# A change to a kernel

A Trainium2 kernel in Tile. Each change is traced through the code before it is run; then its result is given, and at the end why.

## The inputs

From the reference program:

~~~python
D_MODEL = 1024
BATCH = 1
SEQ = 1024
DEPTH = 1
N_MIXERS = 2
EPS = 1e-6
PLE_DIM = 256
SSD_EXPAND = 2
SSD_D_INNER = SSD_EXPAND * D_MODEL
SSD_HEAD_DIM = 64
SSD_N_HEADS = SSD_D_INNER // SSD_HEAD_DIM
SSD_N_GROUPS = 4
SSD_D_STATE = 128
SSD_CONV = 4
SSD_CHUNK = 128
SSD_CONV_DIM = SSD_D_INNER + 2 * SSD_N_GROUPS * SSD_D_STATE
SSD_IN_DIM = SSD_D_INNER + SSD_CONV_DIM + SSD_N_HEADS
SB_HEAD_DIM = 128
SB_N_HEADS = D_MODEL // SB_HEAD_DIM
SB_Q_BLOCK = 128
MOE_GROUPS = 8
MOE_EXPERTS_PER_GROUP = 8
MOE_EXPERTS = MOE_GROUPS * MOE_EXPERTS_PER_GROUP
MOE_TOP_K = 2
MOE_D_FF = 512
MOE_ROW_BLOCK = 128
N_SSD_LAYERS = (DEPTH + N_MIXERS - 1) // N_MIXERS
N_SB_LAYERS = DEPTH // N_MIXERS
kernel_name = "hybrid_ssd_stickbreaking_hmoe"
~~~

The reference program's inputs, by name, type and shape:

~~~text
x: float32 [1, 1024, 1024]
p: float32 [1, 1, 1024, 256]
ssd_norm: float32 [1, 1024]
ssd_w_in: float32 [1, 1024, 5152]
ssd_conv_w: float32 [1, 4, 3072]
ssd_conv_b: float32 [1, 3072]
ssd_dt_bias: float32 [1, 32]
ssd_a_log: float32 [1, 32]
ssd_d: float32 [1, 32]
ssd_gnorm: float32 [1, 2048]
ssd_w_out: float32 [1, 2048, 1024]
sb_norm: float32 [0, 1024]
sb_w_qkv: float32 [0, 1024, 3072]
sb_w_o: float32 [0, 1024, 1024]
moe_norm: float32 [1, 1024]
moe_w_rg: float32 [1, 1024, 8]
moe_b_rg: float32 [1, 8]
moe_w_re: float32 [1, 1024, 64]
moe_b_re: float32 [1, 64]
moe_w_gate: float32 [1, 64, 1024, 512]
moe_w_up: float32 [1, 64, 1024, 512]
moe_w_down: float32 [1, 64, 512, 1024]
ple_norm: float32 [1, 1024]
ple_w_gate: float32 [1, 1024, 1024]
ple_b_gate: float32 [1, 1024]
ple_w_proj: float32 [1, 256, 1024]
final_norm: float32 [1024]
~~~

## The kernel

This version passes the check below.

~~~python
import math
from contextlib import ExitStack
import concourse.bass as bass
import concourse.tile as tile
from concourse import mybir
F32 = mybir.dt.float32
F32R = mybir.dt.float32r
BF = mybir.dt.bfloat16
I32 = mybir.dt.int32
U32 = mybir.dt.uint32
AF = mybir.ActivationFunctionType
OP = mybir.AluOpType
PSUM = bass.MemoryType.PSUM
DRAM = bass.MemoryType.DRAM
T, D = 1024, 1024
DI, NH, HD, NG, NS, Q = 2048, 32, 64, 4, 128, 128
NCH = T // Q
KD = D // 128
HT, HC = T // 2, NCH // 2
EPS = 1e-6
NE, NGR, EPG, FF = 64, 8, 8, 512
CAP, GCAP = 64, 256
PD = 256
NOROW = 1.0e6
RING = 7
def bcast_rows(ap, n, off, width, extra=None):
    return bass.AP(tensor=ap.tensor, offset=ap.offset + off, ap=[[0, n]] + (extra or []) + [[1, width]])
def r_(ap):
    return ap.bitcast(F32)
class K:
    def __init__(self, tc, a, out):
        self.tc, self.nc, self.a, self.out = tc, tc.nc, a, out
        self.ctx = ExitStack()
    def pool(self, name, bufs=1, space=None, stack=None, **kw):
        if space is not None:
            kw["space"] = space
        return (stack or self.ctx).enter_context(self.tc.tile_pool(name=name, bufs=bufs, **kw))
    def rsqrt(self, out, ssq, n, tmp):
        nc = self.nc
        a, s, r = tmp
        nc.vector.tensor_scalar(a, ssq, 1.0 / n, EPS, op0=OP.mult, op1=OP.add)
        nc.scalar.activation(s, a, AF.Sqrt)
        nc.vector.reciprocal(r, s)
        nc.vector.tensor_mul(s, r, r)
        nc.vector.tensor_mul(s, s, a)
        nc.vector.tensor_scalar(s, s, -0.5, 1.5, op0=OP.mult, op1=OP.add)
        nc.vector.tensor_mul(out, r, s)
    def split(self, dst_h, dst_l, src):
        self.nc.scalar.activation(dst_h, src, AF.Copy)
        self.nc.vector.tensor_sub(dst_l, src, r_(dst_h))
    def consts(self):
        nc = self.nc
        c = self.c = self.pool("consts")
        jp = c.tile([128, 128], F32, name="jp")
        nc.gpsimd.iota(jp, pattern=[[1, 128]], base=0, channel_multiplier=-1,
                       allow_small_or_imprecise_dtypes=True)
        self.ident = c.tile([128, 128], F32, name="ident")
        nc.vector.tensor_scalar(self.ident, jp, 0.0, None, op0=OP.is_equal)
        self.tri = c.tile([128, 128], F32, name="tri")
        nc.vector.tensor_scalar(self.tri, jp, 0.0, None, op0=OP.is_ge)
        self.jp = jp
        self.ones = c.tile([128, 1], F32, name="ones")
        nc.vector.memset(self.ones, 1.0)
        self.iota = c.tile([128, 512], F32, name="iota")
        nc.gpsimd.iota(self.iota, pattern=[[1, 512]], base=0, channel_multiplier=0,
                       allow_small_or_imprecise_dtypes=True)
        self.tris = c.tile([128, 128], BF, name="tris")
        nc.vector.tensor_scalar(self.tris, jp, 0.0, None, op0=OP.is_gt)
        self.onesb = c.tile([128, 128], BF, name="onesb")
        nc.vector.memset(self.onesb, 1.0)
        self.flag = c.tile([1, 4], I32, name="flag")
        self.gd = c.tile([128, 8, NE], F32, name="gd")
    def ssd(self, st):
        nc, tc, a = self.nc, self.tc, self.a
        self.yn = self.pool("yn_d", space=DRAM).tile([DI, T], F32, name="yn")
        acd = self.pool("ac_d", space=DRAM).tile([NH, T], F32, name="acd")
        kw = dict(stack=st, reuse_waits="tile")
        vec = self.pool("vec", **kw)
        convw = vec.tile([128, 24, 4], F32, name="convw")
        convb = vec.tile([128, 24], F32, name="convb")
        gn = vec.tile([128, 16], F32, name="gn")
        dsk = vec.tile([128, 16], F32, name="dsk")
        db = vec.tile([128, NH], F32, name="db")
        al = vec.tile([128, NH], F32, name="al")
        wd = vec.tile([128, KD, NH], F32, name="wd")
        wdh = vec.tile([128, KD, NH], F32R, name="wdh")
        wdl = vec.tile([128, KD, NH], F32R, name="wdl")
        g_bc = vec.tile([128, D], F32, name="g_bc")
        carry = vec.tile([128, 24, 3], F32, name="carry")
        stc = [vec.tile([128, 8, HD], F32, name=f"stc{g}") for g in range(NG)]
        wk = self.pool("wk", 2, **kw)
        xbcp = self.pool("xbc", 14, **kw)
        zp = self.pool("zp", 8, **kw)
        rawp = self.pool("raw", 3, **kw)
        wraw = self.pool("wraw", 3, **kw)
        wsp = self.pool("wsp", 2, **kw)
        xTp = self.pool("xT", 1, **kw)
        w_in = a["w_in"].rearrange("(k p) c -> p k c", p=128)
        nc.sync.dma_start(g_bc, bcast_rows(a["ssd_norm"], 128, 0, D))
        def small_loads():
            nc.sync.dma_start(wd, w_in[:, :, 2 * DI + 1024:2 * DI + 1024 + NH])
            for t_, n in ((convw, "convw"), (convb, "convb"), (gn, "gnorm"), (dsk, "dskip")):
                nc.scalar.dma_start(t_, a[n])
            nc.scalar.dma_start(db, bcast_rows(a["dt_bias"], 128, 0, NH))
            nc.scalar.dma_start(al, bcast_rows(a["a_log"], 128, 0, NH))
            nc.scalar.activation(al, al, AF.Exp)
            self.split(wdh, wdl, wd)
        def x_half(hf):
            xh = xTp.tile([128, KD, HT], F32R, name="xh")
            xl = xTp.tile([128, KD, HT], F32R, name="xl")
            for i in range(HC):
                t = hf * HC + i
                xt = wk.tile([128, D], F32, name="ac")
                nc.sync.dma_start(xt, a["x"][t * 128:(t + 1) * 128, :])
                xs = wk.tile([128, D], F32, name="ec")
                ss = wk.tile([128, 1], F32, name="ss")
                nc.scalar.activation(xs, xt, AF.Square, accum_out=ss)
                rs = wk.tile([128, 1], F32, name="rs1")
                self.rsqrt(rs, ss, D, [wk.tile([128, 1], F32, name=f"tm{n}") for n in range(3)])
                nc.vector.scalar_tensor_tensor(xs, xt, rs, g_bc, op0=OP.mult, op1=OP.mult)
                ts = slice(i * 128, (i + 1) * 128)
                for k0 in range(0, KD, 4):
                    pt = self.ps_tp.tile([128, 4, 128], F32, name="tp")
                    for k in range(4):
                        nc.tensor.transpose(pt[:, k], xs[:, (k0 + k) * 128:(k0 + k + 1) * 128], self.ident)
                    self.split(xh[:, k0:k0 + 4, ts], xl[:, k0:k0 + 4, ts], pt)
            return xh, xl
        def mm3(ps, wh, wl, x):
            for k in range(KD):
                nc.tensor.matmul(ps, lhsT=wh[:, k], rhs=x[0][:, k], start=(k == 0), stop=False)
                nc.tensor.matmul(ps, lhsT=wh[:, k], rhs=x[1][:, k], start=False, stop=False)
                nc.tensor.matmul(ps, lhsT=wl[:, k], rhs=x[0][:, k], start=False, stop=(k == KD - 1))
        def step_sizes(hf, x):
            dT = wk.tile([NH, HT], F32, name="dT", bufs=1)
            ps = self.ps_mm.tile([128, 512], F32, name="mm")
            mm3(ps[:NH], wdh, wdl, x)
            nc.scalar.activation(dT, ps[:NH], AF.Copy)
            pt = self.ps_tp.tile([128, HC, NH], F32, name="tp")
            for c in range(HC):
                nc.tensor.transpose(pt[:, c], dT[:, c * Q:(c + 1) * Q], self.ident[:NH, :NH])
            sh = [128, HC, NH]
            v, e, s, q = (wk.tile(sh, F32, name=n, bufs=1) for n in ("dv", "de", "ds", "dq"))
            dt_s = wk.tile(sh, F32, name="dt_s")
            acs = wk.tile(sh, F32, name="acs")
            nc.vector.tensor_add(v, pt, db[:, None, :].to_broadcast(sh))
            nc.vector.tensor_scalar(e, v, -1.0, None, op0=OP.mult)
            nc.vector.tensor_tensor(e, e, v, op=OP.min)
            nc.scalar.activation(e, e, AF.Exp)
            nc.vector.tensor_scalar(s, e, 2.0, None, op0=OP.add)
            nc.vector.reciprocal(s, s)
            nc.vector.tensor_mul(s, s, e)
            nc.vector.tensor_mul(q, s, s)
            nc.vector.tensor_scalar(e, q, 2.0 / 17, 2.0 / 15, op0=OP.mult, op1=OP.add)
            for n in (13, 11, 9, 7, 5, 3, 1):
                nc.vector.tensor_mul(e, e, q)
                nc.vector.tensor_scalar(e, e, 2.0 / n, None, op0=OP.add)
            nc.vector.tensor_mul(e, e, s)
            nc.vector.scalar_tensor_tensor(dt_s, v, 0.0, e, op0=OP.max, op1=OP.add)
            nc.vector.scalar_tensor_tensor(q, dt_s, -1.0, al[:, None, :].to_broadcast(sh), op0=OP.mult, op1=OP.mult)
            pa = self.ps_tp.tile(sh, F32, name="tp")
            nc.tensor.matmul(pa, lhsT=self.tri, rhs=q, start=True, stop=True)
            nc.vector.tensor_copy(acs, pa)
            pt = self.ps_tp.tile([NH, HC, 128], F32, name="tp")
            for c in range(HC):
                nc.tensor.transpose(pt[:, c], acs[:, c], self.ident)
            aT = wk.tile([NH, HT], F32, name="aT", bufs=1)
            nc.scalar.activation(aT, pt, AF.Copy)
            nc.sync.dma_start(acd[:, hf * HT:(hf + 1) * HT], aT)
            return dt_s, acs
        def load(*c0):
            w = wraw.tile([128, KD, 256], F32, name="w")
            n = 256 // len(c0)
            for i, c in enumerate(c0):
                nc.sync.dma_start(w[:, :, i * n:(i + 1) * n], w_in[:, :, c:c + n])
            return w
        def proj(w, i, x):
            wh = wsp.tile([128, KD, 128], F32R, name="wh")
            wl = wsp.tile([128, KD, 128], F32R, name="wl")
            self.split(wh, wl, w[:, :, i * 128:(i + 1) * 128])
            ps = self.ps_mm.tile([128, 512], F32, name="mm")
            mm3(ps, wh, wl, x)
            return ps
        def conv_tile(hf, w, i, x, m):
            raw = rawp.tile([128, 3 + HT], F32, name="raw")
            if hf == 0:
                nc.gpsimd.memset(raw[:, 0:3], 0.0)
            else:
                nc.gpsimd.tensor_copy(raw[:, 0:3], carry[:, m])
            ps = proj(w, i, x)
            nc.scalar.activation(raw[:, 3:], ps, AF.Copy)
            if hf == 0:
                nc.gpsimd.tensor_copy(carry[:, m], raw[:, HT:HT + 3])
            o = xbcp.tile([128, HT], F32, name="xbc")
            nc.scalar.activation(o, raw[:, 3:], AF.Identity, scale=convw[:, m, 3:4], bias=convb[:, m:m + 1])
            for j in range(3):
                nc.vector.scalar_tensor_tensor(o, raw[:, j:j + HT], convw[:, m, j:j + 1], o,
                                               op0=OP.mult, op1=OP.add)
            nc.scalar.activation(o, o, AF.Silu)
            return o
        def z_tile(w, i, x):
            o = zp.tile([128, HT], F32, name="z")
            nc.scalar.activation(o, proj(w, i, x), AF.Silu)
            return o
        def project(hf, g, x):
            w = load(2 * DI + g * 128, 2 * DI + 512 + g * 128)
            bT = conv_tile(hf, w, 0, x, 16 + g)
            cT = conv_tile(hf, w, 1, x, 20 + g)
            xT, zT = [], []
            for j in range(2):
                w = load(DI + g * 512 + j * 256)
                xT += [conv_tile(hf, w, i, x, 4 * g + 2 * j + i) for i in range(2)]
            for j in range(2):
                w = load(g * 512 + j * 256)
                zT += [z_tile(w, i, x) for i in range(2)]
            return bT, cT, xT, zT
        def scan(hf, g, dt_s, acs, bT, cT, xT, zT):
            state = stc[g] if hf else None
            hs = slice(8 * g, 8 * g + 8)
            yzs = []
            ms = wk.tile([128, HC], F32, name="ms")
            for c in range(HC):
                cg = hf * HC + c
                cs = slice(c * Q, (c + 1) * Q)
                ac = wk.tile([128, 8, Q], F32, name="ac")
                nc.sync.dma_start(ac, bass.AP(tensor=acd.tensor, offset=acd[8 * g:8 * g + 1, cg * Q:cg * Q + 1].offset,
                                              ap=[[0, 128], [T, 8], [1, Q]]))
                px = self.ps_tp.tile([128, 8, HD], F32, name="tp")
                pxf = px.rearrange("p h d -> p (h d)")
                for j in range(4):
                    nc.tensor.transpose(pxf[:, j * 128:(j + 1) * 128], xT[j][:, cs], self.ident)
                pb = self.ps_tp.tile([128, 2, 128], F32, name="tp")
                nc.tensor.transpose(pb[:, 0], bT[:, cs], self.ident)
                nc.tensor.matmul(pb[:, 1], lhsT=bT[:, cs], rhs=cT[:, cs], start=True, stop=True)
                xc = wk.tile([128, 8, HD], F32, name="xc")
                nc.vector.tensor_mul(xc, px, dt_s[:, c, hs][:, :, None].to_broadcast([128, 8, HD]))
                bt = wk.tile([128, 128], F32, name="bt")
                nc.scalar.activation(bt, pb[:, 0], AF.Copy)
                cbm = wk.tile([128, 128], F32, name="cbm")
                nc.vector.tensor_mul(cbm, pb[:, 1], self.tri)
                ec = wk.tile([128, 8, Q], F32, name="ec")
                nc.scalar.activation(ec, ac, AF.Exp)
                for h in range(8):
                    nc.vector.tensor_scalar(ac[:, h], ac[:, h], acs[:, c, 8 * g + h:8 * g + h + 1], 0.0,
                                            op0=OP.subtract, op1=OP.min)
                nc.scalar.activation(ac, ac, AF.Exp)
                last = cg == NCH - 1
                if not last:
                    xd = wk.tile([128, 8, HD], F32, name="xd")
                    nc.vector.tensor_mul(xd, xc, ac[:, :, Q - 1:Q].to_broadcast([128, 8, HD]))
                    sn = stc[g] if c == HC - 1 else wk.tile([128, 8, HD], F32, name="st")
                    if cg:
                        nc.vector.tensor_mul(sn, state, ec[:, :, Q - 1:Q].to_broadcast([128, 8, HD]))
                nc.vector.tensor_mul(ac, ac, cbm[:, None, :].to_broadcast([128, 8, Q]))
                if cg:
                    nc.gpsimd.tensor_mul(ec, ec, cT[:, cs][:, None, :].to_broadcast([128, 8, Q]))
                py = self.ps_y.tile([128, 4, Q], F32, name="py")
                for h in range(8):
                    o = py[64 * (h % 2):64 * (h % 2) + 64, h // 2]
                    nc.tensor.matmul(o, lhsT=xc[:, h], rhs=ac[:, h], start=True, stop=(cg == 0))
                    if cg:
                        nc.tensor.matmul(o, lhsT=state[:, h], rhs=ec[:, h], start=False, stop=True)
                if not last:
                    pst = self.ps_y.tile([128, 8, HD], F32, name="pst")
                    nc.tensor.matmul(pst, lhsT=bt, rhs=xd, start=True, stop=True)
                    if cg:
                        nc.vector.tensor_add(sn, sn, pst)
                    else:
                        nc.vector.tensor_copy(sn, pst)
                    state = sn
                yz = wk.tile([128, 4, Q], F32, name="yz", bufs=5)
                for j in range(4):
                    nc.vector.scalar_tensor_tensor(yz[:, j], xT[j][:, cs], dsk[:, 4 * g + j:4 * g + j + 1],
                                                   py[:, j], op0=OP.mult, op1=OP.add)
                for j in range(4):
                    nc.vector.tensor_mul(yz[:, j], yz[:, j], zT[j][:, cs])
                yzs.append(yz)
                sq = wk.tile([128, 4, Q], F32, name="sq", bufs=1)
                nc.scalar.activation(sq, yz, AF.Square)
                nc.gpsimd.tensor_add(sq[:, 0:2], sq[:, 0:2], sq[:, 2:4])
                nc.gpsimd.tensor_add(sq[:, 0], sq[:, 0], sq[:, 1])
                pm = self.ps_tp.tile([128, 1], F32, name="tp")
                nc.tensor.matmul(pm, lhsT=sq[:, 0], rhs=self.ones, start=True, stop=True)
                nc.vector.tensor_copy(ms[:, c:c + 1], pm)
            rs = wk.tile([128, HC], F32, name="rs")
            self.rsqrt(rs, ms, 512, [wk.tile([128, HC], F32, name=f"nt{i}") for i in range(3)])
            pr = self.ps_tp.tile([128, HC, 128], F32, name="tp")
            for c in range(HC):
                nc.tensor.transpose(pr[:, c], rs[:, c:c + 1].to_broadcast([128, 128]), self.ident)
            for c in range(HC):
                cg = hf * HC + c
                for j in range(4):
                    nc.vector.scalar_tensor_tensor(yzs[c][:, j], yzs[c][:, j], gn[:, 4 * g + j:4 * g + j + 1],
                                                   pr[:, c], op0=OP.mult, op1=OP.mult)
                nc.sync.dma_start(
                    self.yn[g * 512:(g + 1) * 512, cg * Q:(cg + 1) * Q].rearrange("(j p) t -> p j t", p=128), yzs[c])
        xs_ = [x_half(0), None]
        small_loads()
        pend = None
        for hf in range(2):
            sizes = step_sizes(hf, xs_[hf])
            for g in range(NG):
                tiles = project(hf, g, xs_[hf])
                if hf == 0 and g == NG - 1:
                    xs_[1] = x_half(1)
                scan(hf, g, *sizes, *tiles)
    def out_router(self, st):
        nc, tc, a = self.nc, self.tc, self.a
        dp = self.pool("hd_p", space=DRAM)
        self.hd = dp.tile([T, D], F32, name="hd")
        self.meta = dp.tile([NGR * GCAP, 8], F32, name="meta")
        cp = self.pool("rc", 1, stack=st, reuse_waits="tile")
        fill = cp.tile([128, 16, 8], F32, name="fill")
        nc.gpsimd.memset(fill, 0.0)
        nc.gpsimd.memset(fill[:, :, 0:1], NOROW)
        nc.gpsimd.memset(fill[:, :, 1:3], -1.0)
        nc.gpsimd.dma_start(self.meta.rearrange("(p s) m -> p s m", p=128), fill)
        wr = cp.tile([128, KD, 72], F32, name="wr")
        nc.scalar.dma_start(wr[:, :, 0:8], a["w_rg"].rearrange("(k p) c -> p k c", p=128))
        nc.scalar.dma_start(wr[:, :, 8:72], a["w_re"].rearrange("(k p) c -> p k c", p=128))
        mg = cp.tile([128, KD], F32, name="mg")
        nc.scalar.dma_start(mg, a["moe_norm_kp"])
        for k in range(KD):
            nc.vector.tensor_scalar(wr[:, k], wr[:, k], mg[:, k:k + 1], None, op0=OP.mult)
        rb = cp.tile([128, 72], F32, name="rb")
        nc.scalar.dma_start(rb[:, 0:8], bcast_rows(a["b_rg"], 128, 0, 8))
        nc.scalar.dma_start(rb[:, 8:72], bcast_rows(a["b_re"], 128, 0, 64))
        macc = cp.tile([128, 72], BF, name="macc")
        nc.vector.memset(macc, 0.0)
        wp = self.pool("wo", 2, stack=st, reuse_waits="tile")
        rp = self.pool("rt", 2, stack=st, reuse_waits="tile")
        po_p, pr_p = self.ps_mm, self.ps_tp
        wo = a["w_out"].rearrange("(k p) c -> p k c", p=128)
        for t0, n in ((0, 2), (2, 2), (4, 2), (6, 2)):
            po = [[po_p.tile([128, 512], F32, name="mm") for _ in range(2)] for _ in range(n)]
            for k in range(16):
                if k % 2 == 0:
                    w = wp.tile([128, 2, D], F32, name="w")
                    nc.sync.dma_start(w, wo[:, k:k + 2])
                wh = wp.tile([128, D], F32R, name="wh")
                wl = wp.tile([128, D], F32R, name="wl")
                self.split(wh, wl, w[:, k % 2])
                y = wp.tile([128, 256], F32, name="y", bufs=3)
                nc.scalar.dma_start(y[:, :n * 128], self.yn[k * 128:(k + 1) * 128, t0 * 128:(t0 + n) * 128])
                yh = wp.tile([128, 256], F32R, name="yh")
                yl = wp.tile([128, 256], F32R, name="yl")
                self.split(yh[:, :n * 128], yl[:, :n * 128], y[:, :n * 128])
                for i in range(n):
                    for hf in range(2):
                        cs, ts = slice(hf * 512, hf * 512 + 512), slice(i * 128, i * 128 + 128)
                        nc.tensor.matmul(po[i][hf], lhsT=yh[:, ts], rhs=wh[:, cs], start=(k == 0), stop=False)
                        nc.tensor.matmul(po[i][hf], lhsT=yh[:, ts], rhs=wl[:, cs], start=False, stop=False)
                        nc.tensor.matmul(po[i][hf], lhsT=yl[:, ts], rhs=wh[:, cs], start=False, stop=(k == 15))
            for i in range(n):
                t = t0 + i
                h = rp.tile([128, D], F32, name="h")
                nc.sync.dma_start(h, a["x"][t * 128:(t + 1) * 128])
                for hf in range(2):
                    cs = slice(hf * 512, hf * 512 + 512)
                    nc.vector.tensor_add(h[:, cs], h[:, cs], po[i][hf])
                nc.sync.dma_start(self.hd[t * 128:(t + 1) * 128], h)
                self.route(t, h, rp, pr_p, wr, rb, macc)
        pc = pr_p.tile([1, 72], F32, name="tp")
        nc.tensor.matmul(pc, lhsT=self.onesb[:, 0:1], rhs=macc, start=True, stop=True)
        cm = rp.tile([1, 4], F32, name="cm")
        nc.vector.tensor_reduce(cm[:, 0:1], pc[:, 0:8], axis=mybir.AxisListType.X, op=OP.max)
        nc.vector.tensor_reduce(cm[:, 1:2], pc[:, 8:72], axis=mybir.AxisListType.X, op=OP.max)
        nc.vector.tensor_scalar(cm[:, 2:3], cm[:, 0:1], float(GCAP), None, op0=OP.is_gt)
        nc.vector.scalar_tensor_tensor(cm[:, 3:4], cm[:, 1:2], float(CAP), cm[:, 2:3], op0=OP.is_gt, op1=OP.max)
        nc.vector.tensor_copy(self.flag[:, 0:1], cm[:, 3:4])
    def route(self, t, h, rp, pr_p, wr, rb, macc):
        nc = self.nc
        X = mybir.AxisListType.X
        def tl(name, w, dt=F32):
            return rp.tile([128, w], dt, name=name)
        me = tl("me", 8)
        u = tl("u", D)
        ss = tl("ss", 1)
        nc.scalar.activation(u, h, AF.Square, accum_out=ss)
        self.rsqrt(me[:, 5:6], ss, D, [tl(f"rt{i}", 1) for i in range(3)])
        nc.vector.tensor_scalar(u, h, me[:, 5:6], None, op0=OP.mult)
        uT = rp.tile([128, KD, 128], F32, name="uT", bufs=1)
        for k0 in (0, 4):
            pt = pr_p.tile([128, 4, 128], F32, name="tp")
            for k in range(4):
                nc.tensor.transpose(pt[:, k], u[:, (k0 + k) * 128:(k0 + k + 1) * 128], self.ident)
            nc.scalar.activation(uT[:, k0:k0 + 4], pt, AF.Copy)
        pl = pr_p.tile([128, 72], F32, name="tp")
        for k in range(KD):
            nc.tensor.matmul(pl, lhsT=uT[:, k], rhs=wr[:, k], start=(k == 0), stop=(k == KD - 1))
        L = tl("L", 72)
        nc.vector.tensor_add(L, pl, rb)
        mx = tl("mx", 8)
        ix = tl("ix", 8, U32)
        nc.vector.max(mx, L[:, 0:8])
        nc.vector.max_index(ix, mx, L[:, 0:8])
        gi = tl("gi", 1)
        nc.vector.tensor_copy(gi, ix[:, 0:1])
        nm = tl("nm", 1)
        nc.vector.tensor_scalar(nm, mx[:, 0:1], -1.0, None, op0=OP.mult)
        eg = tl("eg", 8)
        sg = tl("sg", 1)
        nc.scalar.activation(eg, L[:, 0:8], AF.Exp, bias=nm, accum_out=sg)
        gw = tl("gw", 1)
        nc.vector.reciprocal(gw, sg)
        M = tl("M", 72, BF)
        og = tl("og", 8)
        nc.vector.tensor_scalar(og, self.iota[:, 0:8], gi, None, op0=OP.is_equal)
        em = rp.tile([128, NGR, EPG], F32, name="em")
        nc.vector.tensor_mul(em, L[:, 8:72].rearrange("p (g e) -> p g e", g=NGR),
                             og[:, :, None].to_broadcast([128, NGR, EPG]))
        es = tl("es", 8)
        nc.vector.tensor_reduce(es, em.rearrange("p g e -> p e g"), axis=X, op=OP.add)
        mx2 = tl("mx2", 8)
        ix2 = tl("ix2", 8, U32)
        nc.vector.max(mx2, es)
        nc.vector.max_index(ix2, mx2, es)
        ei = tl("ei", 2)
        nc.vector.tensor_copy(ei, ix2[:, 0:2])
        d = tl("d", 4)
        nc.vector.tensor_sub(d[:, 0:1], mx2[:, 1:2], mx2[:, 0:1])
        nc.scalar.activation(d[:, 1:2], d[:, 0:1], AF.Exp)
        nc.vector.tensor_scalar(d[:, 2:3], d[:, 1:2], 1.0, None, op0=OP.add)
        nc.vector.reciprocal(d[:, 3:4], d[:, 2:3])
        nc.vector.tensor_mul(me[:, 3:4], d[:, 3:4], gw)
        nc.vector.tensor_mul(me[:, 4:5], me[:, 3:4], d[:, 1:2])
        id_ = tl("id", 2)
        g8 = tl("g8", 1)
        nc.vector.tensor_scalar(g8, gi, float(EPG), None, op0=OP.mult)
        nc.vector.tensor_scalar(id_, ei, g8, None, op0=OP.add)
        oh = rp.tile([128, 2, NE], F32, name="oh")
        for k in range(2):
            nc.vector.tensor_scalar(oh[:, k], self.iota[:, 0:NE], id_[:, k:k + 1], None, op0=OP.is_equal)
        nc.vector.tensor_copy(M[:, 0:8], og)
        nc.vector.tensor_add(M[:, 8:72], oh[:, 0], oh[:, 1])
        gt = tl("gt", NE)
        nc.vector.tensor_scalar(gt, oh[:, 1], me[:, 4:5], None, op0=OP.mult)
        nc.vector.scalar_tensor_tensor(self.gd[:, t], oh[:, 0], me[:, 3:4], gt, op0=OP.mult, op1=OP.add)
        pp = pr_p.tile([128, 72], F32, name="tp")
        nc.tensor.matmul(pp, lhsT=self.tris, rhs=M, start=True, stop=(t == 0))
        if t:
            nc.tensor.matmul(pp, lhsT=self.onesb, rhs=macc, start=False, stop=True)
        nc.vector.tensor_add(macc, macc, M)
        pos = tl("pos", 4)
        scr = tl("scr", NE)
        nc.vector.scalar_tensor_tensor(scr[:, 0:8], og, 1.0, pp[:, 0:8], op0=OP.mult, op1=OP.mult,
                                       accum_out=pos[:, 0:1])
        for k in range(2):
            nc.vector.scalar_tensor_tensor(scr, oh[:, k], 1.0, pp[:, 8:72], op0=OP.mult, op1=OP.mult,
                                           accum_out=pos[:, 1 + k:2 + k])
        nc.vector.scalar_tensor_tensor(me[:, 1:3], ei, float(CAP), pos[:, 1:3], op0=OP.mult, op1=OP.add)
        nc.vector.memset(me[:, 6:8], 0.0)
        nc.gpsimd.iota(me[:, 0:1], pattern=[[0, 1]], base=t * 128, channel_multiplier=1,
                       allow_small_or_imprecise_dtypes=True)
        de = tl("de", 3)
        nc.vector.tensor_scalar(de[:, 0:1], pos[:, 0:1], float(GCAP), NOROW, op0=OP.is_ge, op1=OP.mult)
        nc.vector.scalar_tensor_tensor(de[:, 1:2], gi, float(GCAP), pos[:, 0:1], op0=OP.mult, op1=OP.add)
        di = tl("di", 1, I32)
        nc.vector.tensor_add(di, de[:, 0:1], de[:, 1:2])
        nc.gpsimd.indirect_dma_start(out=self.meta, out_offset=bass.IndirectOffsetOnAxis(ap=di[:, 0:1], axis=0),
                                     in_=me, in_offset=None, bounds_check=NGR * GCAP - 1, oob_is_err=False)
    def moe_weights(self, st):
        nc, a = self.nc, self.a
        cp = self.pool("mc", 1, stack=st, reuse_waits="tile")
        wpg = cp.tile([128, KD, D], F32, name="wpg")
        nc.scalar.dma_start(wpg, a["ple_w_gate"].rearrange("(k p) c -> p k c", p=128))
        wpp = cp.tile([128, 2, D], F32, name="wpp")
        nc.scalar.dma_start(wpp, a["ple_w_proj"].rearrange("(k p) c -> p k c", p=128))
        pn = cp.tile([128, KD], F32, name="pn")
        nc.scalar.dma_start(pn, a["ple_norm_kp"])
        bg = cp.tile([128, D], F32, name="bg")
        nc.scalar.dma_start(bg, bcast_rows(a["ple_b_gate"], 128, 0, D))
        fn = cp.tile([128, D], F32, name="fn")
        nc.scalar.dma_start(fn, bcast_rows(a["final_norm"], 128, 0, D))
        mgp = cp.tile([128, KD], F32, name="mgp")
        nc.scalar.dma_start(mgp, a["moe_norm_pk"])
        for k in range(KD):
            nc.gpsimd.tensor_scalar(wpg[:, k], wpg[:, k], pn[:, k:k + 1], 1.0, op0=OP.mult, op1=OP.mult)
        self.pl = (wpg, wpp, bg, fn, mgp)
    def moe_buffers(self, st):
        nc = self.nc
        hp = self.pool("hgp", 1, stack=st, reuse_waits="tile")
        self.hgs, self.pgs = [], []
        for i in range(3):
            hg = hp.tile([128, 2, D], F32, name=f"hg{i}")
            nc.gpsimd.memset(hg, 0.0)
            self.hgs.append(hg)
            pg = hp.tile([128, 2, PD], F32, name=f"pg{i}")
            nc.gpsimd.memset(pg, 0.0)
            self.pgs.append(pg)
        self.ring = self.pool("ring", RING, stack=st, reuse_waits="tile")
    def moe(self, s2, sa):
        nc, tc, a = self.nc, self.tc, self.a
        wpg, wpp, bg, fn, mgp = self.pl
        hgs, pgs, ring = self.hgs, self.pgs, self.ring
        kw = dict(stack=sa, reuse_waits="tile")
        gp = self.pool("gp", 1, **kw)
        wk = self.pool("wk2", 1, **kw)
        ps1 = self.pool("psb", 1, PSUM, sa, reuse_waits="tile")
        ps2 = self.pool("psc", 2, PSUM, sa, reuse_waits="tile")
        wg = a["w_gate"].rearrange("e (p k) f -> e p k f", k=KD)
        wu = a["w_up"].rearrange("e (p k) f -> e p k f", k=KD)
        wd = a["w_down"].rearrange("e (p k) c -> e p k c", k=4)
        def half(src, e, k0, n):
            w = ring.tile([128, 2048], F32, name="w")
            w3 = w.rearrange("p (k f) -> p k f", k=n)
            nc.sync.dma_start(w3, src[e, :, k0:k0 + n])
            return w3
        G = {}
        def fetch(g):
            m = gp.tile([128, 2, 8], F32, name="m", bufs=3)
            nc.scalar.dma_start(m, self.meta[g * GCAP:(g + 1) * GCAP].rearrange("(i p) c -> p i c", p=128))
            ix = gp.tile([128, 2], I32, name="ix", bufs=3)
            nc.vector.tensor_copy(ix, m[:, :, 0])
            hg, pg = hgs[g % 3], pgs[g % 3]
            for i in range(2):
                off = bass.IndirectOffsetOnAxis(ap=ix[:, i:i + 1], axis=0)
                nc.gpsimd.indirect_dma_start(out=hg[:, i], out_offset=None, in_=self.hd, in_offset=off,
                                             bounds_check=T - 1, oob_is_err=False)
                nc.gpsimd.indirect_dma_start(out=pg[:, i], out_offset=None, in_=a["p"], in_offset=off,
                                             bounds_check=T - 1, oob_is_err=False)
            G[g] = (m, ix, hg, pg)
        def prep(g):
            m, ix, hg, pg = G[g]
            S = gp.tile([128, 2, 512], F32R, name="S")
            ST = gp.tile([128, 2, 4, 128], F32R, name="ST", bufs=2)
            gw = gp.tile([128, 4], F32, name="gw", bufs=2)
            XT = gp.tile([128, KD, 512], F32, name="XT")
            pw = ps1.tile([128, 4], F32, name="pt")
            Sw = []
            for i in range(2):
                s0 = wk.tile([128, 512], F32, name="s0")
                s1 = wk.tile([128, 512], F32, name="s1")
                sw = wk.tile([128, 512], F32, name="sw", bufs=2)
                nc.vector.tensor_scalar(s0, self.iota, m[:, i, 1:2], None, op0=OP.is_equal)
                nc.vector.tensor_scalar(s1, self.iota, m[:, i, 2:3], None, op0=OP.is_equal)
                nc.vector.tensor_add(S[:, i], s0, s1)
                nc.vector.tensor_scalar(s1, s1, m[:, i, 4:5], None, op0=OP.mult)
                nc.vector.scalar_tensor_tensor(sw, s0, m[:, i, 3:4], s1, op0=OP.mult, op1=OP.add)
                Sw.append(sw)
                pt = ps2.tile([128, 4, 128], F32, name="pc")
                for j in range(4):
                    nc.tensor.transpose(pt[:, j], r_(S[:, i, j * 128:(j + 1) * 128]), self.ident)
                nc.scalar.activation(ST[:, i], pt, AF.Copy)
            for j in range(4):
                for i in range(2):
                    nc.tensor.matmul(pw[:, j:j + 1], lhsT=Sw[i][:, j * 128:(j + 1) * 128], rhs=self.ones,
                                     start=(i == 0), stop=(i == 1))
            nc.vector.tensor_copy(gw, pw)
            for k0 in range(0, KD, 2):
                uh, ul = [], []
                for i in range(2):
                    src = hg[:, i].rearrange("q (p k) -> q k p", k=KD)[:, k0:k0 + 2]
                    h_ = wk.tile([128, 2, 128], F32R, name="uh", bufs=4)
                    l_ = wk.tile([128, 2, 128], F32R, name="ul", bufs=4)
                    nc.scalar.activation(h_, src, AF.Copy, scale=m[:, i, 5:6])
                    nc.vector.scalar_tensor_tensor(l_, src, m[:, i, 5:6], r_(h_), op0=OP.mult, op1=OP.subtract)
                    uh.append(h_)
                    ul.append(l_)
                for k in range(2):
                    px = ps2.tile([128, 512], F32, name="pc")
                    for i in range(2):
                        nc.tensor.matmul(px, lhsT=uh[i][:, k], rhs=S[:, i], start=(i == 0), stop=False)
                        nc.tensor.matmul(px, lhsT=ul[i][:, k], rhs=S[:, i], start=False, stop=(i == 1))
                    nc.scalar.activation(XT[:, k0 + k], px, AF.Copy, scale=mgp[:, k0 + k:k0 + k + 1])
            G[g] += (ST, gw, XT)
        def mm2(ps, xt, w, n, k0, K, cs=slice(None)):
            for k in range(n):
                for b in range(2):
                    nc.tensor.matmul(ps[64 * b:64 * b + 64], lhsT=xt(k0 + k, b), rhs=w[b][:, k, cs],
                                     start=(k0 + k == 0), stop=(k0 + k == K - 1))
        P = {}
        def xt_of(g, j):
            XT = G[g][6]
            return lambda k, b: XT[:, k, (2 * j + b) * 64:(2 * j + b) * 64 + 64]
        def up(g, j, which):
            src, name = ((wg, "pgate"), (wu, "pup"))[which]
            e = g * EPG + 2 * j
            ps = ps1.tile([128, 512], F32, name=name)
            for k0 in (0, 4):
                w = [half(src, e + b, k0, 4) for b in range(2)]
                mm2(ps, xt_of(g, j), w, 4, k0, KD)
            if which == 0:
                sg = wk.tile([128, 512], F32, name="sg")
                nc.scalar.activation(sg, ps, AF.Silu)
                P[g, j] = sg
                return
            sg = P[g, j]
            gw = G[g][5]
            hh = wk.tile([128, 4, 128], F32, name="hh")
            nc.vector.scalar_tensor_tensor(hh.rearrange("q k p -> q p k"), sg.rearrange("q (p k) -> q p k", k=4),
                                           gw[:, j:j + 1], ps.rearrange("q (p k) -> q p k", k=4),
                                           op0=OP.mult, op1=OP.mult)
            pt = ps1.tile([128, 4, 128], F32, name="pt")
            for k in range(4):
                nc.tensor.transpose(pt[:, k], hh[:, k], self.ident)
            hT = wk.tile([128, 4, 128], F32, name="hT")
            nc.scalar.activation(hT, pt, AF.Copy)
            P[g, j] = hT
        def down(g, j):
            hg, ST, hT = G[g][2], G[g][4], P.pop((g, j))
            e = g * EPG + 2 * j
            py = [ps1.tile([128, 512], F32, name=f"py{hf}") for hf in range(2)]
            for k0 in (0, 2):
                w = [half(wd, e + b, k0, 2) for b in range(2)]
                for hf in range(2):
                    mm2(py[hf], lambda k, b: hT[:, k, 64 * b:64 * b + 64], w, 2, k0, 4,
                        slice(hf * 512, hf * 512 + 512))
            for hf in range(2):
                cs = slice(hf * 512, hf * 512 + 512)
                yh = wk.tile([128, 512], F32R, name="yh")
                yl = wk.tile([128, 512], F32R, name="yl")
                self.split(yh, yl, py[hf])
                for i in range(2):
                    pc = ps2.tile([128, 512], F32, name="pc")
                    nc.tensor.matmul(pc, lhsT=ST[:, i, j], rhs=yh, start=True, stop=False)
                    nc.tensor.matmul(pc, lhsT=ST[:, i, j], rhs=yl, start=False, stop=True)
                    nc.vector.tensor_add(hg[:, i, cs], hg[:, i, cs], pc)
        def ple(h, p, store, wk=wk, ps2=ps2):
            v = wk.tile([128, D], F32, name="v")
            ss = wk.tile([128, 2], F32, name="ss")
            tmp = [wk.tile([128, 1], F32, name=f"n{i}") for i in range(3)]
            nc.scalar.activation(v, h, AF.Square, accum_out=ss[:, 0:1])
            self.rsqrt(ss[:, 0:1], ss[:, 0:1], D, tmp)
            nc.vector.tensor_scalar(v, h, ss[:, 0:1], None, op0=OP.mult)
            vT = wk.tile([128, KD, 128], F32, name="vT")
            for k0 in (0, 4):
                pt = ps2.tile([128, 4, 128], F32, name="pc")
                for k in range(4):
                    nc.tensor.transpose(pt[:, k], v[:, (k0 + k) * 128:(k0 + k + 1) * 128], self.ident)
                nc.scalar.activation(vT[:, k0:k0 + 4], pt, AF.Copy)
            pt = ps2.tile([128, 2, 128], F32, name="pc")
            for k in range(2):
                nc.tensor.transpose(pt[:, k], p[:, k * 128:(k + 1) * 128], self.ident)
            pT = wk.tile([128, 2, 128], F32, name="pT")
            nc.scalar.activation(pT, pt, AF.Copy)
            for hf in range(2):
                cs = slice(hf * 512, hf * 512 + 512)
                pq = ps2.tile([128, 512], F32, name="pc")
                for k in range(KD):
                    nc.tensor.matmul(pq, lhsT=vT[:, k], rhs=wpg[:, k, cs], start=(k == 0), stop=(k == KD - 1))
                gt = wk.tile([128, 512], F32, name="gt")
                nc.vector.tensor_add(gt, pq, bg[:, cs])
                nc.scalar.activation(gt, gt, AF.Sigmoid)
                pq = ps2.tile([128, 512], F32, name="pc")
                for k in range(2):
                    nc.tensor.matmul(pq, lhsT=pT[:, k], rhs=wpp[:, k, cs], start=(k == 0), stop=(k == 1))
                nc.vector.tensor_mul(gt, gt, pq)
                nc.vector.tensor_add(h[:, cs], h[:, cs], gt)
            nc.scalar.activation(v, h, AF.Square, accum_out=ss[:, 1:2])
            self.rsqrt(ss[:, 1:2], ss[:, 1:2], D, tmp)
            nc.vector.scalar_tensor_tensor(v, h, ss[:, 1:2], fn, op0=OP.mult, op1=OP.mult)
            store(v)
        def ple_g(g, i):
            m, ix, hg, pg = G[g][:4]
            ple(hg[:, i], pg[:, i], lambda v: nc.gpsimd.indirect_dma_start(
                out=self.out, out_offset=bass.IndirectOffsetOnAxis(ap=ix[:, i:i + 1], axis=0), in_=v, in_offset=None,
                bounds_check=T - 1, oob_is_err=False))
        late = []
        fetch(0)
        fetch(1)
        seq = [(g, j) for g in range(NGR) for j in range(4)]
        for n, (g, j) in enumerate(seq):
            if j == 0:
                prep(g)
            up(g, j, 0)
            if n:
                down(*seq[n - 1])
            up(g, j, 1)
            if j == 0 and g:
                for i in range(2):
                    late.append((g - 1, i))
            if j == 3:
                for x in late:
                    ple_g(*x)
                late = []
                if g + 2 < NGR:
                    fetch(g + 2)
        down(*seq[-1])
        for x in late + [(NGR - 1, 0), (NGR - 1, 1)]:
            ple_g(*x)
        sa.close()
        s2.close()
        self.general(ple, mgp)
    def all(self):
        self.consts()
        tail, sa = ExitStack(), ExitStack()
        ps = ExitStack()
        self.ps_mm = self.pool("ps_mm", 4, PSUM, ps)
        self.ps_tp = self.pool("ps_tp", 2, PSUM, ps)
        self.ps_y = self.pool("ps_y", 1, PSUM, ps)
        self.ssd(sa)
        sa.close()
        self.moe_weights(tail)
        s2 = ExitStack()
        self.moe_buffers(s2)
        sa = ExitStack()
        self.out_router(sa)
        sa.close()
        ps.close()
        self.moe(s2, sa)
        tail.close()
    def general(self, ple, mgp):
        nc, tc, a = self.nc, self.tc, self.a
        over = nc.values_load(self.flag[:, 0:1], min_val=0, max_val=1)
        with tc.If(over != 0):
            st = ExitStack()
            bp = self.pool("fb", 1, stack=st)
            ps = self.pool("fps", 1, PSUM, st)
            ps2 = self.pool("fps2", 2, PSUM, st)
            hs = bp.tile([128, 8, D], F32, name="hs")
            uT = bp.tile([128, KD, T], F32, name="fuT")
            nc.sync.dma_start(hs, self.hd.rearrange("(t p) c -> p t c", p=128))
            for t in range(8):
                v = bp.tile([128, D], F32, name="v")
                ss = bp.tile([128, 1], F32, name="fss")
                tmp = [bp.tile([128, 1], F32, name=f"n{i}") for i in range(3)]
                nc.scalar.activation(v, hs[:, t], AF.Square, accum_out=ss)
                self.rsqrt(ss, ss, D, tmp)
                nc.vector.tensor_scalar(v, hs[:, t], ss, None, op0=OP.mult)
                vk = v.rearrange("q (p k) -> q k p", k=KD)
                for k in range(KD):
                    pt = ps2.tile([128, 128], F32, name="pc")
                    nc.tensor.transpose(pt, vk[:, k], self.ident)
                    nc.scalar.activation(uT[:, k, t * 128:(t + 1) * 128], pt, AF.Copy, scale=mgp[:, k:k + 1])
            with tc.For_i(0, NE, 1) as e:
                ge = bp.tile([128, 8], F32, name="ge")
                nc.vector.tensor_copy(ge, self.gd[:, :, bass.ds(e, 1)].rearrange("p t o -> p (t o)"))
                ws = []
                for n, r in (("w_gate", KD), ("w_up", KD), ("w_down", 4)):
                    w = bp.tile([128, 4096], F32, name="f" + n)
                    nc.sync.dma_start(w, a[n].rearrange("e (p k) f -> e p (k f)", k=r)[bass.ds(e, 1)]
                                      .rearrange("o p f -> (o p) f"))
                    ws.append(w.rearrange("p (k f) -> p k f", k=r))
                for t in range(8):
                    pg = ps.tile([128, 512], F32, name="fpg")
                    pu = ps.tile([128, 512], F32, name="fpu")
                    for pp, w in ((pg, ws[0]), (pu, ws[1])):
                        for k in range(KD):
                            nc.tensor.matmul(pp, lhsT=uT[:, k, t * 128:(t + 1) * 128], rhs=w[:, k],
                                             start=(k == 0), stop=(k == KD - 1))
                    sg = bp.tile([128, 512], F32, name="fsg")
                    nc.scalar.activation(sg, pg, AF.Silu)
                    hh = bp.tile([128, 512], F32, name="fhh")
                    nc.vector.scalar_tensor_tensor(hh, sg, ge[:, t:t + 1], pu, op0=OP.mult, op1=OP.mult)
                    pt = ps2.tile([128, 4, 128], F32, name="pc")
                    for k in range(4):
                        nc.tensor.transpose(pt[:, k], hh.rearrange("q (p k) -> q k p", k=4)[:, k], self.ident)
                    hT = bp.tile([128, 4, 128], F32, name="fhT")
                    nc.scalar.activation(hT, pt, AF.Copy)
                    for hf in range(2):
                        cs = slice(hf * 512, hf * 512 + 512)
                        py = ps2.tile([128, 512], F32, name="pc")
                        for k in range(4):
                            nc.tensor.matmul(py, lhsT=hT[:, k], rhs=ws[2][:, k, cs], start=(k == 0), stop=(k == 3))
                        nc.vector.tensor_add(hs[:, t, cs], hs[:, t, cs], py)
            for t in range(8):
                p = bp.tile([128, PD], F32, name="fp")
                nc.sync.dma_start(p, a["p"][t * 128:(t + 1) * 128])
                ple(hs[:, t], p, lambda v: nc.sync.dma_start(self.out[t * 128:(t + 1) * 128], v), bp, ps2)
            st.close()
def _inputs(i):
    import numpy as np
    c = np.ascontiguousarray
    kp = lambda v, n: c(v.reshape(n, 128).T)
    return {
        "x": c(i["x"][0]), "p": c(i["p"][0, 0]), "w_in": c(i["ssd_w_in"][0]), "ssd_norm": c(i["ssd_norm"][0]),
        "convw": c(i["ssd_conv_w"][0].reshape(4, 24, 128).transpose(2, 1, 0)),
        "convb": kp(i["ssd_conv_b"][0], 24), "gnorm": kp(i["ssd_gnorm"][0], 16),
        "dskip": kp(np.repeat(i["ssd_d"][0], HD), 16),
        "dt_bias": c(i["ssd_dt_bias"][0]), "a_log": c(i["ssd_a_log"][0]), "w_out": c(i["ssd_w_out"][0]),
        "moe_norm_kp": kp(i["moe_norm"][0], 8), "moe_norm_pk": c(i["moe_norm"][0].reshape(128, 8)),
        "w_rg": c(i["moe_w_rg"][0]), "w_re": c(i["moe_w_re"][0]),
        "b_rg": c(i["moe_b_rg"][0]), "b_re": c(i["moe_b_re"][0]),
        "w_gate": c(i["moe_w_gate"][0]), "w_up": c(i["moe_w_up"][0]), "w_down": c(i["moe_w_down"][0]),
        "ple_norm_kp": kp(i["ple_norm"][0], 8), "ple_w_gate": c(i["ple_w_gate"][0]),
        "ple_b_gate": c(i["ple_b_gate"][0]), "ple_w_proj": c(i["ple_w_proj"][0]), "final_norm": c(i["final_norm"]),
    }
def kernel(**inputs):
    import numpy as np
    import concourse.bacc as _bacc
    from concourse.bass_utils import run_bass_kernel_spmd as _run
    arrays = {f"in_{n}_dram": v for n, v in _inputs({n: np.asarray(v) for n, v in inputs.items()}).items()}
    nc = _bacc.Bacc("TRN2", target_bir_lowering=False, num_devices=1)
    aps = {n[3:-5]: nc.dram_tensor(n, v.shape, mybir.dt.from_np(v.dtype), kind="ExternalInput").ap()
           for n, v in arrays.items()}
    out = nc.dram_tensor("out_0_dram", (T, D), F32, kind="ExternalOutput").ap()
    with tile.TileContext(nc) as tc:
        k = K(tc, aps, out)
        with k.ctx:
            k.all()
    r = _run(nc, [arrays], core_ids=[0])
    return np.asarray(r.results[0]["out_0_dram"]).reshape(1, T, D)
~~~

## The check

Each version is built for the chip and then run in the instruction-level simulator with its race detector on. The run must end, and the outputs must be finite and agree with the reference within bounds. A version can fail by a data race, a semaphore race, a deadlock, NaN or inf, wrong values, a read of memory that it has not written, or a refusal by the build. The simulator fills memory that was never written with NaN and refuses most reads of bytes that still belong to an earlier tile. Tile gives a tile its slot at its first write; tiles of one tag take their slots in the order in which the code first writes them, while other ready work may be reordered; a deadlock over slots is found when the kernel is built. The race detector takes semaphore waits and drains, with what follows from them, as order. Queue order serves between TensorE's matmuls and transposes, except in the row-tile case below; on another engine it does not order a compute instruction's write after an earlier compute instruction's read, whatever the distance. It also counts as data races, when nothing orders them, two engines on one PSUM bank and 32-partition quadrant, reads included; two matmuls from different row tiles of one tiling mode into one bank and quadrant; and two Pool instructions in which different Q7 cores both read or both write the same 16 partitions, the cores being counted from each operand's start partition. A wait on an engine's compute instruction covers its earlier compute instructions. Most reads of SBUF or PSUM bytes last written under another tensor's name are refused, padding included.

## Change 1, to the kernel above

~~~diff
--- before.py
+++ after.py
@@ -525,6 +525,7 @@
             ST = gp.tile([128, 2, 4, 128], F32R, name="ST", bufs=2)
             gw = gp.tile([128, 4], F32, name="gw", bufs=2)
             XT = gp.tile([128, KD, 512], F32, name="XT")
+            G[g] += (ST, gw, XT)
             pw = ps1.tile([128, 4], F32, name="pt")
             Sw = []
             for i in range(2):
@@ -546,6 +547,7 @@
                     nc.tensor.matmul(pw[:, j:j + 1], lhsT=Sw[i][:, j * 128:(j + 1) * 128], rhs=self.ones,
                                      start=(i == 0), stop=(i == 1))
             nc.vector.tensor_copy(gw, pw)
+            yield
             for k0 in range(0, KD, 2):
                 uh, ul = [], []
                 for i in range(2):
@@ -562,7 +564,7 @@
                         nc.tensor.matmul(px, lhsT=uh[i][:, k], rhs=S[:, i], start=(i == 0), stop=False)
                         nc.tensor.matmul(px, lhsT=ul[i][:, k], rhs=S[:, i], start=False, stop=(i == 1))
                     nc.scalar.activation(XT[:, k0 + k], px, AF.Copy, scale=mgp[:, k0 + k:k0 + k + 1])
-            G[g] += (ST, gw, XT)
+                yield
         def mm2(ps, xt, w, n, k0, K, cs=slice(None)):
             for k in range(n):
                 for b in range(2):
@@ -579,10 +581,13 @@
             for k0 in (0, 4):
                 w = [half(src, e + b, k0, 4) for b in range(2)]
                 mm2(ps, xt_of(g, j), w, 4, k0, KD)
+                if k0 == 0:
+                    yield
             if which == 0:
                 sg = wk.tile([128, 512], F32, name="sg")
                 nc.scalar.activation(sg, ps, AF.Silu)
                 P[g, j] = sg
+                yield
                 return
             sg = P[g, j]
             gw = G[g][5]
@@ -596,6 +601,7 @@
             hT = wk.tile([128, 4, 128], F32, name="hT")
             nc.scalar.activation(hT, pt, AF.Copy)
             P[g, j] = hT
+            yield
         def down(g, j):
             hg, ST, hT = G[g][2], G[g][4], P.pop((g, j))
             e = g * EPG + 2 * j
@@ -605,6 +611,8 @@
                 for hf in range(2):
                     mm2(py[hf], lambda k, b: hT[:, k, 64 * b:64 * b + 64], w, 2, k0, 4,
                         slice(hf * 512, hf * 512 + 512))
+                if k0 == 0:
+                    yield
             for hf in range(2):
                 cs = slice(hf * 512, hf * 512 + 512)
                 yh = wk.tile([128, 512], F32R, name="yh")
@@ -615,7 +623,9 @@
                     nc.tensor.matmul(pc, lhsT=ST[:, i, j], rhs=yh, start=True, stop=False)
                     nc.tensor.matmul(pc, lhsT=ST[:, i, j], rhs=yl, start=False, stop=True)
                     nc.vector.tensor_add(hg[:, i, cs], hg[:, i, cs], pc)
-        def ple(h, p, store, wk=wk, ps2=ps2):
+            yield
+        def ple(h, p, store, wk=wk, ps2=ps2, psq=None):
+            psq = psq or ps1
             v = wk.tile([128, D], F32, name="v")
             ss = wk.tile([128, 2], F32, name="ss")
             tmp = [wk.tile([128, 1], F32, name=f"n{i}") for i in range(3)]
@@ -628,56 +638,71 @@
                 for k in range(4):
                     nc.tensor.transpose(pt[:, k], v[:, (k0 + k) * 128:(k0 + k + 1) * 128], self.ident)
                 nc.scalar.activation(vT[:, k0:k0 + 4], pt, AF.Copy)
+            yield
             pt = ps2.tile([128, 2, 128], F32, name="pc")
             for k in range(2):
                 nc.tensor.transpose(pt[:, k], p[:, k * 128:(k + 1) * 128], self.ident)
             pT = wk.tile([128, 2, 128], F32, name="pT")
             nc.scalar.activation(pT, pt, AF.Copy)
+            yield
             for hf in range(2):
                 cs = slice(hf * 512, hf * 512 + 512)
-                pq = ps2.tile([128, 512], F32, name="pc")
+                pq = psq.tile([128, 512], F32, name="pq")
                 for k in range(KD):
                     nc.tensor.matmul(pq, lhsT=vT[:, k], rhs=wpg[:, k, cs], start=(k == 0), stop=(k == KD - 1))
+                    if k % 2:
+                        yield
                 gt = wk.tile([128, 512], F32, name="gt")
                 nc.vector.tensor_add(gt, pq, bg[:, cs])
                 nc.scalar.activation(gt, gt, AF.Sigmoid)
-                pq = ps2.tile([128, 512], F32, name="pc")
+                pq = psq.tile([128, 512], F32, name="pq")
                 for k in range(2):
                     nc.tensor.matmul(pq, lhsT=pT[:, k], rhs=wpp[:, k, cs], start=(k == 0), stop=(k == 1))
                 nc.vector.tensor_mul(gt, gt, pq)
                 nc.vector.tensor_add(h[:, cs], h[:, cs], gt)
+                if hf == 0:
+                    yield
             nc.scalar.activation(v, h, AF.Square, accum_out=ss[:, 1:2])
             self.rsqrt(ss[:, 1:2], ss[:, 1:2], D, tmp)
             nc.vector.scalar_tensor_tensor(v, h, ss[:, 1:2], fn, op0=OP.mult, op1=OP.mult)
             store(v)
+            yield
         def ple_g(g, i):
             m, ix, hg, pg = G[g][:4]
-            ple(hg[:, i], pg[:, i], lambda v: nc.gpsimd.indirect_dma_start(
+            return ple(hg[:, i], pg[:, i], lambda v: nc.gpsimd.indirect_dma_start(
                 out=self.out, out_offset=bass.IndirectOffsetOnAxis(ap=ix[:, i:i + 1], axis=0), in_=v, in_offset=None,
                 bounds_check=T - 1, oob_is_err=False))
-        late = []
+        def chain(*gens):
+            for x in gens:
+                yield from x
+        def steps(g):
+            yield from up(g, 0, 0)
+            yield from up(g, 0, 1)
+            for j in range(1, 4):
+                yield from up(g, j, 0)
+                yield from down(g, j - 1)
+                yield from up(g, j, 1)
         fetch(0)
         fetch(1)
-        seq = [(g, j) for g in range(NGR) for j in range(4)]
-        for n, (g, j) in enumerate(seq):
-            if j == 0:
-                prep(g)
-            up(g, j, 0)
-            if n:
-                down(*seq[n - 1])
-            up(g, j, 1)
-            if j == 0 and g:
-                for i in range(2):
-                    late.append((g - 1, i))
-            if j == 3:
-                for x in late:
-                    ple_g(*x)
-                late = []
-                if g + 2 < NGR:
-                    fetch(g + 2)
-        down(*seq[-1])
-        for x in late + [(NGR - 1, 0), (NGR - 1, 1)]:
-            ple_g(*x)
+        for _ in prep(0):
+            pass
+        for g in range(NGR):
+            fill = chain(ple_g(g - 1, 0), ple_g(g - 1, 1)) if g else iter(())
+            for n, _ in enumerate(steps(g)):
+                next(fill, None)
+            for _ in fill:
+                pass
+            if g + 2 < NGR:
+                fetch(g + 2)
+            nxt = prep(g + 1) if g + 1 < NGR else iter(())
+            next(nxt, None)
+            next(nxt, None)
+            for _ in down(g, 3):
+                next(nxt, None)
+            for _ in nxt:
+                pass
+        for _ in chain(ple_g(NGR - 1, 0), ple_g(NGR - 1, 1)):
+            pass
         sa.close()
         s2.close()
         self.general(ple, mgp)
@@ -756,7 +781,8 @@
             for t in range(8):
                 p = bp.tile([128, PD], F32, name="fp")
                 nc.sync.dma_start(p, a["p"][t * 128:(t + 1) * 128])
-                ple(hs[:, t], p, lambda v: nc.sync.dma_start(self.out[t * 128:(t + 1) * 128], v), bp, ps2)
+                for _ in ple(hs[:, t], p, lambda v: nc.sync.dma_start(self.out[t * 128:(t + 1) * 128], v), bp, ps2, ps2):
+                    pass
             st.close()
 def _inputs(i):
     import numpy as np
~~~

### Trace

1. The hunks in order.
 - `prep`: `G[g] += (ST, gw, XT)` moves to just after the four `gp.tile` calls. A `yield` follows the `gw` copy, and another ends each `k0` trip.
 - `up`: yields after `k0 == 0` and at both ends. Touches tags `pgate`, `pup`, `pt`, `sg`, `hh`, `hT`.
 - `down`: a yield after `k0 == 0` and one at the end. Touches `py0`, `py1`, `pc`, `yh`, `yl`.
 - `ple`: new argument `psq`, new PSUM tag `pq`, and several yields.
 - `ple_g`: returns the generator.
 - Driver: `chain`, `steps`, and a new group loop; `late` and `seq` go.
 - `general`: drains `ple` with `psq=ps2`.

2. Generators that are never driven. `prep`, `up`, `down` and `ple` now emit nothing unless iterated. `prep(0)` is drained by `for _ in prep(0)`. Each later `nxt` gets two `next` calls, further ones during `down(g, 3)`, then `for _ in nxt: pass`. `fill` is drained after the `steps` loop. Group 7's two `ple_g` are drained by the last `chain`, and `general` loops over `ple`. `steps(g)` has eight `up` and three `down`, and `down(g, 3)` has its own loop. No call is left undriven.

3. Tuple order. `m, ix, hg, pg = G[g]` runs when `prep` starts, with four entries; then the tuple has seven. `XT = G[g][6]`, `gw = G[g][5]`, `ST = G[g][4]` match. `ple_g` slices `[:4]`. At g=0, `prep(1)` needs `G[1]`, set by `fetch(1)`. At g=1, `prep(2)` needs `fetch(2)`, emitted at the end of trip 0's fill phase, before `prep(1)` of that trip. The last `fetch` is `fetch(7)` at g=5, ahead of `prep(7)` at g=6. Registering the handles early writes no data: does any reader come before the data? `up(g+1, ...)` is emitted only after `nxt` is drained, so `XT` and `gw` are written by then.

4. PSUM room. `psb`, bufs 1: `pt`, `pgate`, `pup`, `py0`, `py1` were five banks, and `pq` makes six. `psc` with `pc` at bufs 2 adds two: eight banks of 2 KiB, 16 KiB per partition. The Trainium skill's PSUM page gives eight banks, so this is exactly full. The earlier pools, closed by `ps.close()`, also total 4 + 2 + 2 (`py`, `pst`) = 8. In `general`, after `sa.close()`, the tags are `fpg`, `fpu`, two `pc` and two `pq`: six. There `psq or ps1` gets the open `ps2`, not the closed `ps1`. No SBUF tile is added.

5. Could a tile held across a yield have its slot claimed by another generator, giving a cycle?
 - `pgate`/`pup` span the `up` yield; the partner is `ple`, which uses only `pc`, `pq` and its own `wk` names.
 - `py0`/`py1` span the `down` yield; the partner is `ple` or `prep`, which do not use them.
 - `pq` spans yields with an open accumulation, but only `ple` uses it, and `chain` finishes one `ple` before starting the next. Its second `pq` (the projection) is first written after `tensor_add(gt, pq, ...)` reads the first; the hf=1 one after `tensor_mul(gt, gt, pq)`.
 - Every `pc` is written and read between two yields: in `ple` each `pt` is copied before its yield, in `prep` each `px` goes to `XT` before the yield, in `down` each `pc` is added to `hg` without a yield.
 - `pt` in `ps1` carries `pw`, copied to `gw` before `prep`'s first yield; in `up` it is copied to `hT` without a yield.
 Each reuser's first write follows the last access of the tile it replaces in emitted order, so no slot cycle closes.

6. SBUF tags of one or two slots. `XT` and `S` are bufs 1. `prep(g+1)` starts after `steps(g)` has emitted `up(g, 3, 1)`, the last reader of XT(g); S(g) was last read in `prep(g)`. `ST` is bufs 2: during `down(g, 3)`, ST(g) and ST(g+1) live together; ST(g+2) comes after `down(g+1, 2)`, when ST(g) is dead. `gw` is alike. `uh`, `ul` bufs 4 take two per trip, read before its yield. `sg`: `up(g, 0, 0)` writes, `up(g, 0, 1)` reads, then `up(g, 1, 0)` rewrites. `hT` of j=0 is read by `down(g, 0)` before `up(g, 1, 1)` makes the next; hT(g,3) is read by `down(g, 3)` before `up(g+1, 0, 1)`. `v`, `vT`, `pT`, `gt`, `ss` belong to `ple` alone, one after another. `ring` is used only by `up` and `down`, never interleaved with each other, four halves per call at most in sequence.

7. Group buffers, three deep. At g=2, `fetch(4)` writes `hgs[1]`, which held group 1. `fill` for group 1, stores included, is emitted before it. `m` and `ix` at bufs 3 reuse group 1's slots, likewise finished. Group 1's `ple` read `hg` after `down(1, 3)`, emitted at the end of trip g=1. The final trip: `down(7, 3)`, then `ple_g(7, ·)`. Every add into `hg[g]` precedes its `ple` in program order, and Tile turns those accesses into waits.

8. Do interleaved accumulation groups damage each other? `pq` is left open with k=1, 3, 5 done while `up` issues `start=True` into `pgate`. The PSUM page says `first_mm` clears bits only in the output's own 2 KiB bank, and each tag has its own bank, so the partial sum stands. In `up`, b=0 and b=1 start at partitions 0 and 64, different quadrants, and all operands have K=128, so no different row tiles arise. Collision between engines: VectorE reads `pq` while TensorE writes `pgate`, in different banks.

9. Counts. `steps` yields 16 + 6 = 22; one `ple` yields 1 + 1 + 4 + 1 + 4 + 1 = 12, two give 24. The drain after the loop emits the remaining two. `prep` yields 1 + 4; two are taken first, two during `down`, the rest drained. No `StopIteration` escapes, since `next` has a default.

10. Closures. `ple_g`'s lambda captures its own call's `ix`, `i`; `general`'s captures `t`, consumed in the same trip. `hT` in `down`'s lambda is local. Values and operand types match the earlier ones; only emission order and the PSUM tag and banks of the `pq` tiles moved.

11. Weighing. The riskiest new access is the `pq` accumulation held open across yields beside `up` and `down`; it closes on its own tag in an eighth bank and on `psq.tile([128, 512], F32, name="pq")` having only sequential users. No fault was found, so the forecast is a pass, with small doubt over the full PSUM and the scheduler.

Verdict before the run: it passes the check (chance of passing: 90 in 100).

### Result

The version passed the check.

## Why change 1 passed

A near version deadlocked:

~~~text
DeadlockException: Deadlock detected!
Tile ix_9560 (needed by I-9561, InstTensorCopy from kernel.py::513) is waiting for a slot of tag 'ix' (without tag= or offset=, a tile's tag is its name) of pool 'gp' (bufs=3); all of that tag's slots are held by ix_8373, ix_8389, ix_8851.
Tile m_11772 (needed by I-11773, InstDMACopy from kernel.py::511) is waiting for a slot of tag 'm' (without tag= or offset=, a tile's tag is its name) of pool 'gp' (bufs=3); all of that tag's slots are held by m_10296, m_11034, m_9558.
[cut]
~~~

From that version to this one:

~~~diff
--- before.py
+++ after.py
@@ -691,8 +691,8 @@
             for n, _ in enumerate(steps(g)):
                 next(fill, None)
-                if n == 18 and g + 2 < NGR:
-                    fetch(g + 2)
             for _ in fill:
                 pass
+            if g + 2 < NGR:
+                fetch(g + 2)
             nxt = prep(g + 1) if g + 1 < NGR else iter(())
             next(nxt, None)
~~~

The riskiest place is where `fetch(g + 2)` stands. With `bufs=3`, group g+2's `ix` takes group g-1's slot, and `ix` of g-1 is read until the store in `ple_g(g - 1, 1)`. This version emits `fetch(g + 2)` after `for _ in fill: pass`, so that store comes first. The kernel before the change likewise ran the `late` calls before its `fetch`.

The near version fetched at `n == 18`, after 19 `next(fill, None)` calls. That is 12 yields of the first `ple` and 7 of the second; the store comes on the 24th. At g=1 the `ix` of fetch(3) thus needs group 0's slot while group 0's last reader is still to be emitted. This fits the message: `ix_9560` waits, and `ix_8373`, `ix_8389`, `ix_8851` are by order the tiles of groups 0, 1 and 2. `m_11772` is likely downstream, needing the slot of `m_9558`, the stuck fetch's own `m`.

The printed part of the message does not show the closing edge, but the code gives it. `hgs[g % 3]` makes fetch(3) gather into group 0's `hg`, with the new `ix` as offsets. The accesses to `hg[:, 1]` that `ple_g(0, 1)` has still to emit, and through them its store, therefore wait for that gather; the gather waits for the copy into `ix`, and the copy waits for the slot that only the store frees. That one tag's tiles are first written in the order of the code comes from the check's text; that a slot frees only after every access to its tile is Tile's release rule, and the message shows the slots as held.

On a chip. No chip run of this version is shown, and a pass in the simulator leaves that open.

The trace in hindsight. Step 7 decided it: "`fill` for group 1, stores included, is emitted before it", and "`m` and `ix` at bufs 3 reuse group 1's slots, likewise finished". That is the order the near version broke. Step 9's counts recount correctly: 22 yields in `steps`, 12 in one `ple`, 24 in two, so two remain for the drain. Step 11 named the `pq` accumulation as the riskiest access, whereas the near version failed over `ix`. The pass settles for the build and simulator the doubt about full PSUM and the scheduler.

To carry over. When work is interleaved through generators, count the yields to find which reads of a rotating tile are still unemitted when the next tile of that tag is first written.
